# A change to a kernel

A Trainium2 kernel in Tile. Each change is traced through the code before it is run; then its result is given, and at the end why.

## The reference

~~~python
import math
import jax, jax.numpy as jnp
from jax import lax
import numpy as np
D_MODEL = 1024
BATCH = 1
SEQ = 1024
DEPTH = 1
DEC_BATCH = 8
DEC_SEQ = 8
PAST_LEN = 8192
PAGE_SIZE = 128
D_MIX = D_MODEL
D_CONV = D_MIX // 2
CONV_GROUPS = 8
CONV_W = 31
D_V = D_MIX - D_CONV
GLA_HEADS = 4
D_K = D_V // 2
HEAD_K = D_K // GLA_HEADS
HEAD_V = D_V // GLA_HEADS
GATE_RANK = 16
GATE_NORM = 16.0
CHUNK = 64
EPS = 1e-6
SPLITS_SIZES = (D_CONV, D_CONV, D_CONV, D_K, D_K, D_V, D_V, GATE_RANK)
D_IN = sum(SPLITS_SIZES)
SPLIT_POINTS = tuple(int(s) for s in np.cumsum(SPLITS_SIZES)[:-1])
kernel_name = "hymba_conformer_conv_gla_decoder_step"
def rms_norm(x, g):
    xf = x.astype(jnp.float32)
    y = xf * lax.rsqrt(jnp.mean(xf * xf, axis=-1, keepdims=True) + EPS)
    return (y * g.astype(jnp.float32)).astype(x.dtype)
def group_layer_norm(x, g, b):
    shp = x.shape
    xf = x.astype(jnp.float32).reshape(shp[:-1] + (CONV_GROUPS, shp[-1] // CONV_GROUPS))
    mu = jnp.mean(xf, axis=-1, keepdims=True)
    var = jnp.mean(jnp.square(xf - mu), axis=-1, keepdims=True)
    y = ((xf - mu) * lax.rsqrt(var + EPS)).reshape(shp)
    return (y * g.astype(jnp.float32) + b.astype(jnp.float32)).astype(x.dtype)
def depthwise_causal_conv(u, buf, w, b):
    full = jnp.concatenate([buf.astype(u.dtype), u], axis=1)
    y = lax.conv_general_dilated(full, w[:, None, :].astype(u.dtype), window_strides=(1,),
                                 padding='VALID', dimension_numbers=('NWC', 'WIO', 'NWC'),
                                 feature_group_count=u.shape[-1])
    return y + b.astype(u.dtype), full[:, -(CONV_W - 1):, :]
def gla_chunked(q, k, v, g, S0):
    B, T, H, dk = q.shape
    c = math.gcd(T, CHUNK)
    n = T // c
    def to_chunks(a):
        return a.astype(jnp.float32).reshape(B, n, c, H, a.shape[-1]).transpose(1, 0, 3, 2, 4)
    qc = to_chunks(q) * (dk ** -0.5)
    kc, vc, gc = to_chunks(k), to_chunks(v), to_chunks(g)
    mask = jnp.tril(jnp.ones((c, c), dtype=bool))
    def step(S, inp):
        qi, ki, vi, gi = inp
        bcum = jnp.cumsum(gi, axis=-2)
        q_t = qi * jnp.exp(bcum)
        k_t = ki * jnp.exp(-bcum)
        attn = jnp.where(mask, jnp.einsum('bhtd,bhsd->bhts', q_t, k_t), 0.0)
        o = jnp.einsum('bhtd,bhdv->bhtv', q_t, S) + jnp.einsum('bhts,bhsv->bhtv', attn, vi)
        b_last = bcum[:, :, -1, :]
        k_dec = ki * jnp.exp(b_last[:, :, None, :] - bcum)
        S = S * jnp.exp(b_last)[..., None] + jnp.einsum('bhsd,bhsv->bhdv', k_dec, vi)
        return S, o
    S, o = lax.scan(step, S0.astype(jnp.float32), (qc, kc, vc, gc))
    o = o.transpose(1, 0, 3, 2, 4).reshape(B, T, H, v.shape[-1])
    return o, S
def mixer_layer(x, conv_buf, S0, norm_g, w_in, w_alpha, b_alpha, conv_w, conv_b,
                cn_g, cn_b, w_pw, b_pw, gla_g, w_out):
    B, T, _ = x.shape
    h = rms_norm(x, norm_g)
    proj = jnp.einsum('btd,de->bte', h, w_in.astype(h.dtype))
    a, gl, zc, q, k, v, zg, lr = jnp.split(proj, SPLIT_POINTS, axis=-1)
    u = a * jax.nn.sigmoid(gl)
    cv, new_buf = depthwise_causal_conv(u, conv_buf, conv_w, conv_b)
    cv = jax.nn.silu(group_layer_norm(cv, cn_g, cn_b))
    cv = jnp.einsum('btc,ce->bte', cv, w_pw.astype(cv.dtype)) + b_pw.astype(cv.dtype)
    cv = cv * jax.nn.silu(zc)
    gk = jax.nn.log_sigmoid((jnp.einsum('btr,rk->btk', lr, w_alpha.astype(lr.dtype))
                             + b_alpha.astype(lr.dtype)).astype(jnp.float32)) / GATE_NORM
    o, S = gla_chunked(q.reshape(B, T, GLA_HEADS, HEAD_K), k.reshape(B, T, GLA_HEADS, HEAD_K),
                       v.reshape(B, T, GLA_HEADS, HEAD_V), gk.reshape(B, T, GLA_HEADS, HEAD_K), S0)
    o = o * lax.rsqrt(jnp.mean(o * o, axis=-1, keepdims=True) + EPS) * gla_g.astype(jnp.float32)
    o = o.reshape(B, T, D_V).astype(x.dtype) * jax.nn.silu(zg)
    out = jnp.einsum('bte,ed->btd', jnp.concatenate([cv, o], axis=-1), w_out.astype(x.dtype))
    return x + out, new_buf, S
def setup_inputs(seed: int = 0) -> dict:
    key = jax.random.key(seed)
    ks = jax.random.split(key, 20)
    f = jnp.float32
    nrm = lambda k_, shp, s: jax.random.normal(k_, shp, f) * s
    return {
        "x_prompt": nrm(ks[0], (BATCH, SEQ, D_MODEL), 1.0),
        "x_sample": nrm(ks[1], (DEC_BATCH, DEC_SEQ, D_MODEL), 1.0),
        "cache_conv": nrm(ks[2], (DEPTH, DEC_BATCH, CONV_W - 1, D_CONV), 0.5),
        "state_gla": nrm(ks[3], (DEPTH, DEC_BATCH, GLA_HEADS, HEAD_K, HEAD_V), 0.5),
        "norm_g": 1.0 + nrm(ks[4], (DEPTH, D_MODEL), 0.02),
        "w_in": nrm(ks[5], (DEPTH, D_MODEL, D_IN), D_MODEL ** -0.5),
        "w_alpha": nrm(ks[6], (DEPTH, GATE_RANK, D_K), GATE_RANK ** -0.5),
        "b_alpha": nrm(ks[7], (DEPTH, D_K), 0.1),
        "conv_w": nrm(ks[8], (DEPTH, CONV_W, D_CONV), CONV_W ** -0.5),
        "conv_b": nrm(ks[9], (DEPTH, D_CONV), 0.02),
        "cn_g": 1.0 + nrm(ks[10], (DEPTH, D_CONV), 0.02),
        "cn_b": nrm(ks[11], (DEPTH, D_CONV), 0.02),
        "w_pw": nrm(ks[12], (DEPTH, D_CONV, D_CONV), D_CONV ** -0.5),
        "b_pw": nrm(ks[13], (DEPTH, D_CONV), 0.02),
        "gla_g": 1.0 + nrm(ks[14], (DEPTH, HEAD_V), 0.02),
        "w_out": nrm(ks[15], (DEPTH, D_MIX, D_MODEL), D_MIX ** -0.5),
        "final_g": 1.0 + nrm(ks[16], (D_MODEL,), 0.02),
    }
def reference(x_prompt, x_sample, cache_conv, state_gla, norm_g, w_in, w_alpha, b_alpha,
              conv_w, conv_b, cn_g, cn_b, w_pw, b_pw, gla_g, w_out, final_g):
    hp, hs = x_prompt, x_sample
    conv_p, gla_p, conv_s, gla_s = [], [], [], []
    for l in range(DEPTH):
        lw = (norm_g[l], w_in[l], w_alpha[l], b_alpha[l], conv_w[l], conv_b[l],
              cn_g[l], cn_b[l], w_pw[l], b_pw[l], gla_g[l], w_out[l])
        buf0 = jnp.zeros((BATCH, CONV_W - 1, D_CONV), hp.dtype)
        S0 = jnp.zeros((BATCH, GLA_HEADS, HEAD_K, HEAD_V), jnp.float32)
        hp, bp, Sp = mixer_layer(hp, buf0, S0, *lw)
        hs, bs, Ss = mixer_layer(hs, cache_conv[l], state_gla[l], *lw)
        conv_p.append(bp); gla_p.append(Sp); conv_s.append(bs); gla_s.append(Ss)
    y_prompt = rms_norm(hp, final_g)
    y_sample = rms_norm(hs, final_g)
    return (y_prompt, y_sample, jnp.stack(conv_p), jnp.stack(gla_p), jnp.stack(conv_s), jnp.stack(gla_s))
_first_inputs = setup_inputs
def setup_inputs(seed=0):
    import zlib
    import numpy as np
    out = dict(_first_inputs(seed))
    spreads = {}
    factors = {'conv_b': 5.859, 'cn_g': 8.0, 'cn_b': 8.0, 'b_pw': 7.462, 'gla_g': 7.493, 'final_g': 2.863}
    for name, (base, spread) in spreads.items():
        noise = np.random.default_rng([zlib.crc32(name.encode()), seed]).standard_normal(out[name].shape)
        drawn = base * np.exp(spread * noise) if base else spread * noise
        out[name] = __import__('jax').numpy.asarray(drawn.astype(out[name].dtype))
    for name, factor in factors.items():
        out[name] = (out[name] * factor).astype(out[name].dtype)
    return out
_narrow_inputs = setup_inputs
def setup_inputs(seed=0):
    out = dict(_narrow_inputs(seed))
    wider = {'cn_g': 5.33, 'cn_b': 5.04, 'b_pw': 4.15, 'gla_g': 4.18, 'final_g': 3.23}
    for name, times in wider.items():
        mean = out[name].mean()
        out[name] = (mean + times * (out[name] - mean)).astype(out[name].dtype)
    return out
_drawn_inputs = setup_inputs
def setup_inputs(seed=0):
    import zlib
    import numpy as np
    out = dict(_drawn_inputs(seed))
    spreads = {}
    factors = {}
    for name, (base, spread) in spreads.items():
        noise = np.random.default_rng([zlib.crc32(name.encode()), seed]).standard_normal(out[name].shape)
        drawn = base * np.exp(spread * noise) if base else spread * noise
        out[name] = __import__('jax').numpy.asarray(drawn.astype(out[name].dtype))
    for name, factor in factors.items():
        out[name] = (out[name] * factor).astype(out[name].dtype)
    return out
~~~

## The kernel

This version passes the check below. Parts that the changes do not touch are left out, as marked.

~~~python
from contextlib import ExitStack
import numpy as np
import concourse.bass as bass
from concourse import mybir
F32 = mybir.dt.float32
F32R = mybir.dt.float32r
U32 = mybir.dt.uint32
AF = mybir.ActivationFunctionType
ALU = mybir.AluOpType
PSUM = bass.MemoryType.PSUM
P = 128
DM = 1024
KT = 8
SEQ = 1024
NB = 8
LB = 8
NTOK = SEQ + NB * LB
NTT = 9
CW = 31
CHUNKS = [(0, 384), (384, 384), (768, 320)]
CT = 4
EPS = 1e-6
GN = 1.0 / 16.0
C_NG, C_BA, C_CW, C_CB, C_CG, C_CBT, C_BP, C_GG, C_EPS, NPAR = 0, 8, 10, 134, 138, 142, 146, 150, 151, 152
K_ID, K_MP, K_MS, K_RST, NCST = 0, 128, 256, 320, 320 + 704
E_A, E_GL, E_ZC, E_Q, E_K, E_V, E_ZG, E_LR = 0, 512, 1024, 1536, 1792, 2048, 2560, 3072
MT_ORDER = []
# ... lines 28 to 31 left out
MT_COL = {"a": E_A, "gl": E_GL, "zc": E_ZC, "q": E_Q, "k": E_K, "zg": E_ZG}
MARGIN = 0
NWARM = 4
STEP = 8
NBIG, NUNIT, NW, NST = 14, 60, 7, 3
MIX_BIG = (5, 6, 7)
WO_BIG = (1, 2, 3)
class Tile_:
    def __init__(self, pool, tag, shape, dt, name):
        self.pool, self.tag, self.shape, self.dt, self.name = pool, tag, list(shape), dt, name
        self.real, self.acc, self.left, self.first = None, [], 0, None
        self.slot, self.before, self.seen = None, None, {}
    def resolve(self):
        if self.real is None:
            tag = self.tag if self.slot is None else f"{self.tag}{self.slot}"
            self.real = self.pool.tile(self.shape, self.dt, name=self.name, tag=tag)
        return self.real
class View:
    def __init__(self, tile, steps, part, idx):
        self.tile, self.steps, self.part, self.idx = tile, steps, part, idx
    @staticmethod
    def of(tile):
        n = int(np.prod(tile.shape[1:]))
        return View(tile, (), (0, tile.shape[0]), np.arange(n).reshape(tile.shape[1:]))
    def __getitem__(self, key):
        key = key if isinstance(key, tuple) else (key,)
        p = key[0]
        part = (self.part[0] + (p.start or 0), self.part[0] + p.stop if p.stop is not None else self.part[1])
        return View(self.tile, self.steps + (("get", key),), part, self.idx[key[1:]])
    def bitcast(self, dt):
        return View(self.tile, self.steps + (("bitcast", dt),), self.part, self.idx)
    def split(self, t):
        return View(self.tile, self.steps + (("split", t),), self.part, self.idx.reshape(-1, t))
    def swap(self):
        return View(self.tile, self.steps + (("swap", 0),), self.part, self.idx.swapaxes(0, 1))
    def bcast(self, shape):
        return View(self.tile, self.steps + (("bcast", list(shape)),), self.part,
                    np.broadcast_to(self.idx, shape[1:]))
    @property
    def n(self):
        return int(self.idx.size)
    def region(self):
        return self.part[0], self.part[1], int(self.idx.min()), int(self.idx.max()) + 1
# ... lines 75 to 86 left out
                a = a.to_broadcast(arg)
        return a
class Op:
    __slots__ = ("eng", "fn", "cost", "table", "prio", "seq", "deps", "users", "wait", "ready", "tiles",
                 "allocs", "start", "end", "bytes", "name")
class Program:
    def __init__(self, slots, reserve):
        self.ops, self.slots, self.reserve = [], slots, reserve
        self.low = self.hold = False
        self.step = self.shift = 0
        self.last_pe = None
        self.chain = None
    def add(self, eng, fn, outs, ins, cost, table=None, nbytes=0):
        o = Op()
        o.eng, o.fn, o.cost, o.table, o.bytes = eng, fn, cost, table, nbytes
        o.seq = len(self.ops)
        o.prio = o.seq + (1 << 20 if self.low else 0)
        if eng == "PE" and self.step:
            o.prio += self.shift
            self.shift += self.step
        o.deps, o.users, o.tiles, o.allocs = set(), [], [], []
        for views, wr in ((ins, False), (outs, True)):
            for v in views:
                if not isinstance(v, View):
                    continue
                r = v.region()
                for (q, w, other) in v.tile.acc:
                    if (wr or w) and other is not o and q[0] < r[1] and r[0] < q[1] and q[2] < r[3] and r[2] < q[3]:
                        o.deps.add(other)
                if wr:
                    v.tile.acc = [x for x in v.tile.acc
                                  if not (r[0] <= x[0][0] and x[0][1] <= r[1] and r[2] <= x[0][2] and x[0][3] <= r[3])]
                v.tile.acc.append((r, wr, o))
                if v.tile not in o.tiles:
                    o.tiles.append(v.tile)
                    v.tile.left += 1
                if v.tile.first is None:
                    v.tile.first = o.seq
        if table is not None:
            if self.chain is not None:
                o.deps.add(self.chain)
            self.chain = o
        if self.hold:
            o.deps.add(self.last_pe)
            self.hold = False
        if eng == "PE":
            self.last_pe = o
        self.ops.append(o)
        return o
    def schedule(self):
        import heapq
        from bisect import bisect_left, insort
        LAT = {"PE": 200 + MARGIN, "DVE": 140 + MARGIN, "ACT": 200 + MARGIN, "POOL": 150, "SP": 900}
        IN = {"PE": 150, "DVE": 0, "ACT": 0, "POOL": 0, "SP": 50}
        free_at = {t: [0.0] * n for t, n in self.slots.items()}
        pend = {t: [] for t in self.slots}
        for o in self.ops:
            o.wait = len(o.deps)
            o.ready = 0.0
            for d in o.deps:
                d.users.append(o)
# ... lines 148 to 151 left out
        t_free = {e: 0.0 for e in LAT}
        events = [(0.0, e) for e in LAT]
        heapq.heapify(events)
        for o in self.ops:
            if o.wait == 0:
                avail[o.eng].append(o)
        table = [next(o.table for o in self.ops if o.table is not None)]
# ... lines 159 to 162 left out
        def can_alloc(o, t):
            need = {}
            for tl in o.tiles:
                if tl.tag in free_at and tl.slot is None:
                    need.setdefault(tl.tag, []).append(tl.first)
            for tag, firsts in need.items():
                have = sum(1 for f in free_at[tag] if f <= t)
                before = min(bisect_left(pend[tag], min(firsts)), self.reserve.get(tag, 1 << 30))
                if have < len(firsts) + before:
                    return False
            return True
        def cross(d, o):
            if d.eng == o.eng:
                return {"PE": 0, "SP": 0}.get(o.eng, 60) if d.eng != "SP" else 900
            return LAT[d.eng] + IN[o.eng]
        while events:
            t, e = heapq.heappop(events)
            if t < t_free[e]:
                continue
            best = None
# ... lines 183 to 200 left out
            if e == "SP":
                t_free[e] = t + 60
                dma[0] = max(dma[0], t) + 450
                dma[1] = max(dma[1], dma[0] + 650) + o.bytes / 360.0
                o.end = dma[1]
            else:
                o.end = t + cost
                t_free[e] = o.end
            done.append(o)
            for tl in o.tiles:
                if tl.tag in free_at and tl.slot is None:
                    o.allocs.append(tl)
                    k = min(range(len(free_at[tl.tag])), key=lambda i: free_at[tl.tag][i])
                    free_at[tl.tag][k] = float("inf")
                    tl.slot = k
# ... lines 216 to 227 left out
            for u in o.users:
                u.ready = max(u.ready, o.end + cross(o, u))
                u.wait -= 1
                if u.wait == 0:
                    avail[u.eng].append(u)
                    heapq.heappush(events, (max(u.ready, t_free[u.eng]), u.eng))
# ... lines 234 to 238 left out
        return sorted(self.ops, key=lambda o: (o.start, o.seq))
    def issue(self, preload, after):
        order = self.schedule()
        table = next(o.table for o in order if o.table is not None)
# ... lines 243 to 255 left out
def build(tc, A, O):
    nc = tc.nc
    ctx = ExitStack()
    V, S, G, T = nc.vector, nc.scalar, nc.gpsimd, nc.tensor
    prog = Program({"big": NBIG, "unit": NUNIT, "wst": NST, "wl": NW, "wh": NW, "ps": 8, "kT": 2, "S": 6, "ss": 2},
                   {"ps": 3, "unit": 6, "big": 2})
    TABLES = {AF.Exp: "natural_log_exp_and_others", AF.Ln: "natural_log_exp_and_others",
              AF.Sigmoid: "sigmoid_and_others", AF.Silu: "silu_and_others"}
    def R(v):
        return v.ap() if isinstance(v, View) else v
    def act(out, in_, func, bias=None, scale=None, accum=None):
        def fn():
            kw = {}
            if bias is not None:
                kw["bias"] = R(bias)
            if scale is not None:
                kw["scale"] = R(scale)
            if accum is not None:
                kw["accum_out"] = R(accum)
            return S.activation(R(out), R(in_), func, **kw)
        extra = 93 * (isinstance(bias, View) + isinstance(scale, View)) + 90 * (accum is not None)
        base = 51 if in_.tile.tag == "ps" else 93
        prog.add("ACT", fn, [out, accum], [in_, bias, scale], out.n / 1.2 + base + extra, TABLES.get(func))
    def stt(out, a, s, b, op0, op1):
        prog.add("DVE", lambda: V.scalar_tensor_tensor(R(out), R(a), R(s), R(b), op0, op1), [out], [a, s, b],
                 out.n / 0.96 + 67 + 62 * isinstance(s, View))
    def tt(out, a, b, op):
        prog.add("DVE", lambda: V.tensor_tensor(R(out), R(a), R(b), op), [out], [a, b], out.n / 0.96 + 67)
    def ts(out, a, s1, s2, op0, op1):
        def fn():
            if op1 is None:
                return V.tensor_scalar(R(out), R(a), R(s1), None, op0)
            return V.tensor_scalar(R(out), R(a), R(s1), R(s2), op0, op1)
        prog.add("DVE", fn, [out], [a, s1, s2], out.n / 0.96 + 130)
    def scan(out, a, b):
        prog.add("DVE", lambda: V.tensor_tensor_scan(R(out), R(a), R(b), 0.0, ALU.mult, ALU.add), [out], [a, b],
                 out.n / 0.96 + 67)
    def vcopy(out, a):
        prog.add("DVE", lambda: V.tensor_copy(R(out), R(a)), [out], [a], out.n / 0.96 + 67)
    def select(out, m, a):
        prog.add("DVE", lambda: V.copy_predicated(R(out), R(m), R(a)), [out], [out, m, a], out.n / 0.96 + 67)
    def vsum(out, a):
        prog.add("DVE", lambda: V.tensor_reduce(R(out), R(a), mybir.AxisListType.X, ALU.add), [out], [a],
                 a.n / 0.96 + 67)
    def fill(out, x):
        prog.add("POOL", lambda: G.memset(R(out), x), [out], [], out.n * 1.04 + 40)
    def zero(out):
        fill(out, 0.0)
    def dma(out, in_, late=False):
        v = out if isinstance(out, View) else in_
        if late:
            prog.hold = True
        prog.add("SP", lambda: nc.sync.dma_start(R(out), R(in_)), [out], [in_], 0,
                 nbytes=v.n * 4 * (v.part[1] - v.part[0]))
    def mm(ps, lhsT, rhs, start, stop):
        n, m = rhs.n, lhsT.n
        c = max(n / 2.4 + 2.5, m / 1.2) if R_DT(rhs) else 2 * max(n / 1.2 + 2.5, m / 1.2)
        prog.add("PE", lambda: T.matmul(R(ps), R(lhsT), R(rhs), start=start, stop=stop, skip_group_check=True),
                 [ps], [lhsT, rhs], c)
    def R_DT(v):
        return v.tile.dt == F32R
    def transpose(out, in_, idn):
        prog.add("PE", lambda: T.transpose(R(out), R(in_), R(idn)), [out], [in_, idn], 109)
    with ctx:
        fixed = ctx.enter_context(tc.tile_pool(name="fixed", bufs=1))
        big = ctx.enter_context(tc.tile_pool(name="big", bufs=1))
        unit = ctx.enter_context(tc.tile_pool(name="unit", bufs=1))
        wst = ctx.enter_context(tc.tile_pool(name="wst", bufs=1))
        wl = ctx.enter_context(tc.tile_pool(name="wl", bufs=1))
        wh = ctx.enter_context(tc.tile_pool(name="wh", bufs=1))
        sm = ctx.enter_context(tc.tile_pool(name="sm", bufs=1))
        psp = ctx.enter_context(tc.tile_pool(name="psp", bufs=1, space=PSUM))
        def VT(pool, tag, shape, dt, name):
            return View.of(Tile_(pool, tag, shape, dt, name))
        def bt(name, dt=F32):
            return VT(big, "big", [P, NTOK], dt, name)
        def un(name, dt=F32):
            return VT(unit, "unit", [P, 384], dt, name)
        def pt(name):
            return VT(psp, "ps", [P, 512], F32, name)
        def split(hi, lo, src):
            act(hi, src, AF.Copy)
            tt(lo, src, hi.bitcast(F32), ALU.subtract)
# ... lines 339 to 341 left out
        ident = cst[:, K_ID:K_ID + P]
# ... lines 343 to 347 left out
        def reset(c):
            return cst[:, K_RST:K_RST + 384] if c < 2 else cst[:, K_RST + 384:K_RST + 704]
        def pc(i, n=1):
            return par[:, i:i + n]
# ... lines 352 to 358 left out
        for t_ in at_p + at_s + lrst:
            zero(t_)
        for t_ in v_s:
            zero(t_[64:128, :])
        hh = [[None] * 3 for _ in range(KT)]
        hl = [[None] * 3 for _ in range(KT)]
        xs = {}
        def x_load(c):
            t0, n = CHUNKS[c]
            for k in range(KT):
                xk = un(f"x{c}_{k}")
                dma(xk[:, :n], A["xT"][:, k, t0:t0 + n])
                xs[(c, k)] = xk
        def rms_chunk(c, first):
            t0, n = CHUNKS[c]
            acc = None
# ... lines 375 to 392 left out
            for k in range(KT):
# ... lines 394 to 396 left out
                split(hh[k][c][:, :n], hl[k][c][:, :n], xk[:, :n])
        def load_split(name, src, k, m):
            st = VT(wst, "wst", [P, k, m], F32, f"s_{name}")
            hi = VT(wh, "wh", [P, k, m], F32R, f"h_{name}")
            lo = VT(wl, "wl", [P, k, m], F32R, f"l_{name}")
            dma(st, src)
            split(hi, lo, st)
            return hi, lo
        mt = {m: i for i, m in enumerate(MT_ORDER)}
        def wtile(kind, i):
            return [load_split(f"{kind}{i}_{h}", A["w_in"][mt[(kind, i)]][:, 4 * h:4 * h + 4, :], 4, P)
                    for h in range(2)]
        def proj_chunk(name, w, c):
            t0, n = CHUNKS[c]
            ps = pt(f"p_{name}_{c}")
            for k in range(KT):
                hi, lo = w[k // 4]
                r_h, r_l = hh[k][c][:, :n], hl[k][c][:, :n]
                mm(ps[:, :n], hi[:, k % 4, :], r_h, k == 0, False)
                mm(ps[:, :n], hi[:, k % 4, :], r_l, False, False)
                mm(ps[:, :n], lo[:, k % 4, :], r_h, False, k == KT - 1)
            return ps[:, :n]
# ... lines 419 to 421 left out
        def conv_start(ct):
            u, us = u_p[ct], u_s[ct]
            def tap(j):
                if j == 0:
                    cv[ct] = bt(f"cv{ct}")
                cvt = cv[ct]
                w = pc(C_CW + ct * CW + j)
                if j == 0:
                    ts(cvt[:, :SEQ], u[:, 0:SEQ], w, pc(C_CB + ct), ALU.mult, ALU.add)
                else:
                    stt(cvt[:, :SEQ], u[:, j:j + SEQ], w, cvt[:, :SEQ], ALU.mult, ALU.add)
            def samples():
                part = None
                for h, (j0, j1) in enumerate(((0, 16), (16, CW))):
                    pr = VT(big, "big", [P, 16, NB * LB], F32, f"pr{ct}_{h}")
                    for j in range(j0, j1):
                        act(pr[:, j - j0, :].split(LB), us[:, :, j:j + LB], AF.Identity if j == 0 else AF.Copy,
                            scale=pc(C_CW + ct * CW + j), bias=pc(C_CB + ct) if j == 0 else None)
                    if h == 0:
                        part = pr
                    else:
                        vsum(pr[:, 15, :], part.swap())
                        vsum(cv[ct][:, SEQ:NTOK], pr.swap())
            for j in range(CW):
                conv_ops.append((tap, j))
            conv_ops.append((lambda j: samples(), 0))
        def conv_tick(n):
            prog.low = True
            for _ in range(min(n, len(conv_ops))):
                f, j = conv_ops.pop(0)
                f(j)
            prog.low = False
        sig = {}
        def gl_chunk(ct, w, c):
            n = CHUNKS[c][1]
            pg = proj_chunk(f"gl{ct}", w, c)
            sig[(ct, c)] = s = un(f"sig{ct}_{c}")
            act(s[:, :n], pg, AF.Sigmoid)
        def a_chunk(ct, w, c):
# ... lines 461 to 469 left out
            if m < n:
                tt(us[:, :, CW - 1:], pa[:, m:n].split(LB),
                   s[:, m:n].split(LB), ALU.mult)
        def u_done(ct):
            dma(O["conv_p"][:, ct], u_p[ct][:, SEQ:SEQ + CW - 1])
            dma(O["conv_s"][:, ct], u_s[ct][:, :, LB:])
            conv_start(ct)
        vt = [[None] * NTT, [None] * NTT]
        lrT = [None] * 3
        def v_weights(p):
            cols = 272 if p == 0 else 256
            return cols, [load_split(f"v{p}{i}", A[f"wv{p}"][i], 2, cols) for i in range(4)]
        def v_tile(p, w, tk):
            cols, w = w
# ... lines 484 to 492 left out
            else:
                vt[p][8] = v = v_s[p]
            ps = pt(f"pv{p}_{tk}")
            o = ps[:rows, :cols]
            for k in range(KT):
                hi, lo = w[k // 2]
                mm(o, hh[k][c][:, ts_], hi[:, k % 2, :], k == 0, False)
                mm(o, hh[k][c][:, ts_], lo[:, k % 2, :], False, False)
                mm(o, hl[k][c][:, ts_], hi[:, k % 2, :], False, k == KT - 1)
            act(v[:rows], ps[:rows, 0:256], AF.Copy)
            if cols > 256:
                st = lrst[tk % 2]
                sv = st.split(64)
                src = ps[:rows, 256:272]
                for a in range(2):
                    act(sv[:rows, a, 0:16].bitcast(F32R), src, AF.Copy)
                for a in range(2):
                    tt(sv[:rows, a, 32:48].bitcast(F32R), src, sv[:rows, a, 0:16], ALU.subtract)
                if off == 0:
                    lrT[c] = un(f"lrT{c}", F32R)
# ... lines 513 to 515 left out
        def vslice(p, tk):
            return vt[p][tk][:, tk % 4, :] if tk < 8 else v_s[p]
# ... lines 518 to 522 left out
        def gates(p, c):
# ... lines 524 to 534 left out
            B = un(f"B{p}_{c}")
# ... lines 536 to 559 left out
        St = [None, None]
        o_t = [None] * 4
        def q_chunk(p, w, c):
            ep = gx[(p, c)][0]
            n = CHUNKS[c][1]
            ps = proj_chunk(f"q{p}", w, c)
            stt(ep[:, :n], ps, 0.125, ep[:, :n], ALU.mult, ALU.mult)
        def k_chunk(p, w, c):
            em = gx[(p, c)][1]
            n = CHUNKS[c][1]
            ps = proj_chunk(f"k{p}", w, c)
            tt(em[:, :n], ps, em[:, :n], ALU.mult)
        def gla_tile(p, tk):
# ... lines 573 to 577 left out
            if tk == 0:
                for j in range(2):
                    o_t[2 * p + j] = bt(f"o{2 * p + j}")
            ph = [pt(f"ph{p}_{tk}_{j}") for j in range(2)]
            for j in range(2):
                r = slice(64 * j, 64 * j + 64)
                mm(ph[j][:, 0:P], km[r, s], qm[r, s], True, True)
            at = [at_p[2 * (tk % 2) + j] for j in range(2)]
            for j in range(2):
                select(at[j], mask_p, ph[j][:, 0:P])
            pk = pt(f"pk{p}_{tk}")
            transpose(pk[:, 0:P], km[:, s], ident)
            kT = VT(sm, "kT", [P, P], F32, f"kT{p}_{tk}")
            act(kT, pk[:, 0:P], AF.Copy)
            for j in range(2):
                r = slice(64 * j, 64 * j + 64)
                if tk > 0:
                    mm(ph[j][:, P:2 * P], St[p][r, :], qm[r, s], True, False)
                mm(ph[j][:, P:2 * P], v[:, j * P:(j + 1) * P], at[j], tk == 0, True)
            pS = pt(f"pS{p}_{tk}")
            for j in range(2):
                r = slice(64 * j, 64 * j + 64)
                mm(pS[r, 0:P], kT[:, r], v[:, j * P:(j + 1) * P], True, True)
            Sn = VT(sm, "S", [P, P], F32, f"S{p}_{tk}")
            cf = g_c[p][:, tk + 1:tk + 2]
            if tk == 0:
                ts(Sn, pS[:, 0:P], cf, None, ALU.mult, None)
            else:
                Sc = VT(sm, "S", [P, P], F32, f"Sc{p}_{tk}")
                act(Sc, St[p], AF.Copy, scale=cf)
                stt(Sn, pS[:, 0:P], cf, Sc, ALU.mult, ALU.add)
            St[p] = Sn
            for j in range(2):
                act(o_t[2 * p + j][:, tk * P:(tk + 1) * P], ph[j][:, P:2 * P], AF.Copy)
            if tk == 7:
                dma(O["gla_p"][:, p], Sn)
        S0s = {}
        def s0_load(p):
            S0s[p] = VT(big, "big", [P, NB, P], F32, f"S0_{p}")
            dma(S0s[p], A["S0"][:, p], late=True)
        def gla_sample(p):
# ... lines 619 to 626 left out
            for j in range(2):
                r = slice(64 * j, 64 * j + 64)
                mm(ph[j][0:64, 0:64], km[r, s], qm[r, s], True, True)
            for j in range(2):
                select(at[j][0:64, :], mask_s, ph[j][0:64, 0:64])
            pk = pt(f"pks{p}")
            transpose(pk[0:64, 0:P], km[:, s], ident)
            kT = VT(sm, "kT", [64, P], F32, f"kTs{p}")
            act(kT, pk[0:64, 0:P], AF.Copy)
            for j in range(2):
                r = slice(64 * j, 64 * j + 64)
                mm(ph[j][:, P:P + 64], v[:, j * P:(j + 1) * P], at[j], True, False)
                for b in range(NB):
                    mm(ph[j][:, P + b * LB:P + (b + 1) * LB], S0[r, b, :],
                       qm[r, n0 + b * LB:n0 + (b + 1) * LB], False, True)
            for j in range(2):
                act(o_t[2 * p + j][:, SEQ:NTOK], ph[j][:, P:P + 64], AF.Copy)
            kms = VT(big, "big", [64, NB, P], F32, f"km{p}")
            zero(kms)
            for b in range(NB):
                select(kms[:, b, :], bm[:, b:b + 1].bitcast(U32).bcast([64, P]), kT)
            for hb in range(2):
                pS = pt(f"pSs{p}_{hb}")
# ... lines 650 to 659 left out
        def rstd(sq, ps, n):
            act(sq[:, :n], ps[:, :n], AF.Ln, bias=eps)
            act(sq[:, :n], sq[:, :n], AF.Exp, scale=-0.5)
        def mean2(name, const, x, n):
            hi, lo = un(f"{name}h", F32R), un(f"{name}l", F32R)
            split(hi[:, :n], lo[:, :n], x)
            ps = pt(f"{name}p")
            mm(ps[:, :n], const, hi[:, :n], True, False)
            mm(ps[:, :n], const, lo[:, :n], False, True)
            return ps
        def o_norm(h, c):
            t0, n = CHUNKS[c]
            o = o_t[h][:, t0:t0 + n]
            sq = un(f"osq{h}_{c}")
            act(sq[:, :n], o, AF.Square)
            ps = mean2(f"on{h}_{c}", one_r, sq[:, :n], n)
            rstd(sq, ps, n)
            stt(o, o, pc(C_GG), sq[:, :n], ALU.mult, ALU.mult)
        def conv_norm(ct, c):
            t0, n = CHUNKS[c]
            x = cv[ct][:, t0:t0 + n]
            pj = mean2(f"pj{c}_{ct}", Jr, x, n)
            sq = un(f"csq{c}_{ct}")
            act(sq[:, :n], pj[:, :n], AF.Square)
            pv = mean2(f"pvar{c}_{ct}", blkr, sq[:, :n], n)
            rstd(sq, pv, n)
            tt(x, pj[:, :n], sq[:, :n], ALU.mult)
        zc = [None] * 4
        mh, ml = {}, {}
        def zc_chunk(i, w, c):
            t0, n = CHUNKS[c]
            if c == 0:
                zc[i] = bt(f"zc{i}")
            ps = proj_chunk(f"zc{i}", w, c)
            act(zc[i][:, t0:t0 + n], ps, AF.Copy)
        def mix_tiles(e_, c):
            if e_ in MIX_BIG:
                if c == 0:
                    mh[e_], ml[e_] = bt(f"mh{e_}", F32R), bt(f"ml{e_}", F32R)
                t0, n = CHUNKS[c]
                return mh[e_][:, t0:t0 + n], ml[e_][:, t0:t0 + n]
            n = CHUNKS[c][1]
            mh[(e_, c)], ml[(e_, c)] = un(f"mh{e_}_{c}", F32R), un(f"ml{e_}_{c}", F32R)
            return mh[(e_, c)][:, :n], ml[(e_, c)][:, :n]
        def mix(e_, c, ts_):
            t0 = CHUNKS[c][0]
            if e_ in MIX_BIG:
                ss_ = slice(t0 + ts_.start, t0 + ts_.stop)
                return mh[e_][:, ss_], ml[e_][:, ss_]
            return mh[(e_, c)][:, ts_], ml[(e_, c)][:, ts_]
        def zg_chunk(i, w, c):
            t0, n = CHUNKS[c]
            ps = proj_chunk(f"zg{i}", w, c)
            z = un(f"zg{i}_{c}")
            act(z[:, :n], ps, AF.Silu)
            tt(z[:, :n], o_t[i][:, t0:t0 + n], z[:, :n], ALU.mult)
            hi, lo = mix_tiles(4 + i, c)
            split(hi, lo, z[:, :n])
        HEAD = (2, 0, 1)
        warm = un("warm")
        zero(warm)
        wps = pt("warm")
        for _ in range(NWARM):
            mm(wps[:, 0:384], warm[:, 0:P], warm, True, True)
# ... lines 724 to 742 left out
        for k_, t_ in enumerate((Jr, blkr, one_r)):
# ... lines 744 to 763 left out
        for tk in range(NTT):
# ... lines 765 to 828 left out
        for c, (t0, n) in enumerate(CHUNKS):
# ... lines 830 to 837 left out
            for e_ in range(4):
                ps = pt(f"pw{c}_{e_}")
                hi, lo = wpw[e_]
                for k in range(4):
                    mm(ps[:, :n], hi[:, k, :], ch[k][:, :n], k == 0, False)
                    mm(ps[:, :n], hi[:, k, :], cl[k][:, :n], False, False)
                    mm(ps[:, :n], lo[:, k, :], ch[k][:, :n], False, k == 3)
                z = zc[e_][:, t0:t0 + n]
                stt(z, ps[:, :n], pc(C_BP + e_), z, ALU.add, ALU.mult)
                hi, lo = mix_tiles(e_, c)
                split(hi, lo, z)
        SPL = [(0, 384), (384, 384), (768, 256)]
        wo = {}
        def wo_load(e_):
            if e_ in WO_BIG:
                hi = VT(big, "big", [P, DM], F32R, f"woh{e_}")
                lo = VT(big, "big", [P, DM], F32R, f"wol{e_}")
                for h in range(2):
                    hs = slice(512 * h, 512 * h + 512)
                    st = VT(wst, "wst", [P, 512], F32, f"s_wo{e_}_{h}")
                    dma(st, A["w_out"][e_][:, hs])
                    split(hi[:, hs], lo[:, hs], st)
                for s_, (c0, n) in enumerate(SPL):
                    wo[(e_, s_)] = hi[:, c0:c0 + n], lo[:, c0:c0 + n]
            else:
                for s_, (c0, n) in enumerate(SPL):
                    st = VT(wst, "wst", [P, 384], F32, f"s_wo{e_}_{s_}")
                    dma(st[:, :n], A["w_out"][e_][:, c0:c0 + n])
                    hi, lo = un(f"woh{e_}_{s_}", F32R), un(f"wol{e_}_{s_}", F32R)
                    split(hi[:, :n], lo[:, :n], st[:, :n])
                    wo[(e_, s_)] = hi[:, :n], lo[:, :n]
        E_ORDER = [4, 5, 6, 7, 0, 1, 2, 3]
        for e_ in E_ORDER:
            wo_load(e_)
        fg = VT(big, "big", [P, DM], F32, "fg")
        dma(fg, A["fg"])
        for tk in range(NTT):
            rows = P if tk < 8 else 64
            c = min(tk // 3, 2)
            off = tk * P - CHUNKS[c][0]
            ts_ = slice(off, off + rows)
            tr = slice(tk * P, tk * P + rows)
            xr = []
            for s_, (c0, n) in enumerate(SPL):
                xt_ = VT((wh, wl)[tk % 2], ("wh", "wl")[tk % 2], [P, 384], F32, f"xr{tk}_{s_}")
                dma(xt_[:rows, :n], A["x"][tr, c0:c0 + n])
                xr.append(xt_[:rows, :n])
            ss = VT(sm, "ss", [P, 6], F32, f"ss{tk}")
            for s_, (c0, n) in enumerate(SPL):
                ps = pt(f"py{tk}_{s_}")
                for i, e_ in enumerate(E_ORDER):
                    m_h, m_l = mix(e_, c, ts_)
                    w_h, w_l = wo[(e_, s_)]
                    mm(ps[:rows, :n], m_h, w_h, i == 0, False)
                    mm(ps[:rows, :n], m_h, w_l, False, False)
                    mm(ps[:rows, :n], m_l, w_h, False, i == 7)
                y = xr[s_]
                tt(y, ps[:rows, :n], y, ALU.add)
                act(ps[:rows, :n], y, AF.Square, accum=ss[:rows, s_:s_ + 1])
            tt(ss[:rows, 3:4], ss[:rows, 0:1], ss[:rows, 1:2], ALU.add)
            tt(ss[:rows, 3:4], ss[:rows, 3:4], ss[:rows, 2:3], ALU.add)
            act(ss[:rows, 4:5], ss[:rows, 3:4], AF.Ln, scale=1.0 / DM, bias=eps[:rows])
            act(ss[:rows, 4:5], ss[:rows, 4:5], AF.Exp, scale=-0.5)
            for s_, (c0, n) in enumerate(SPL):
                stt(xr[s_], xr[s_], ss[:rows, 4:5], fg[:rows, c0:c0 + n], ALU.mult, ALU.mult)
                dma(O["y"][tr, c0:c0 + n], xr[s_])
        with tc.manual_schedule():
            dep = mybir.DependencyInfo(mybir.DependencyClass.Sync, mybir.DependencyReason.ANTI)
            prog.issue(S.preload_act_table_set, lambda i, name: tc.add_manual_dep(i, name, dep, reason="slot"))
_OUTS = {"y": (NTOK, DM), "conv_p": (P, CT, CW - 1), "conv_s": (P, CT, NB, CW - 1),
         "gla_p": (P, 2, P), "gla_s": (P, 2, NB, P)}
def prep(inputs):
# ... lines 910 to 914 left out
    def vcols(p):
        blocks = [w[:, :, E_V + 256 * p:E_V + 256 * p + 256]]
        if p == 0:
            blocks.append(w[:, :, E_LR:E_LR + 16])
        a = np.concatenate(blocks, 2)
        return c(a.reshape(4, 2, P, -1).transpose(0, 2, 1, 3))
    def cols(v):
        return v.reshape(-1, P).T
    par = np.zeros((P, NPAR), np.float32)
# ... lines 924 to 958 left out
def post(r):
    y = r["y"]
    return (y[:SEQ].reshape(1, SEQ, DM), y[SEQ:].reshape(NB, LB, DM),
            np.ascontiguousarray(r["conv_p"].transpose(2, 1, 0)).reshape(1, 1, CW - 1, CT * P),
            np.ascontiguousarray(r["gla_p"].reshape(2, 64, 2, P).transpose(2, 0, 1, 3)).reshape(1, 1, 4, 64, P),
            np.ascontiguousarray(r["conv_s"].transpose(2, 3, 1, 0)).reshape(1, NB, CW - 1, CT * P),
            np.ascontiguousarray(r["gla_s"].reshape(2, 64, 2, NB, P).transpose(3, 2, 0, 1, 4)).reshape(1, NB, 4, 64, P))
def kernel(**inputs):
# ... lines 967 to 971 left out
    A = {k: nc.dram_tensor(f"in_{k}", v.shape, mybir.dt.from_np(v.dtype), kind="ExternalInput").ap()
         for k, v in arrays.items()}
    O = {k: nc.dram_tensor(f"out_{k}", s, F32, kind="ExternalOutput").ap() for k, s in _OUTS.items()}
# ... lines 975 to 979 left out
~~~

## The check

Each version is built for the chip and then run in the instruction-level simulator with its race detector on. The run must end, and the outputs must be finite and agree with the reference within bounds. A version can fail by a data race, a semaphore race, a deadlock, NaN or inf, wrong values, a read of memory that it has not written, or a refusal by the build. The simulator fills memory that was never written with NaN and refuses most reads of bytes that still belong to an earlier tile. Tile gives a tile its slot at its first write; tiles of one tag take their slots in the order in which the code first writes them, while other ready work may be reordered; a deadlock over slots is found when the kernel is built.

## Change 1, to the kernel above

~~~diff
--- before.py
+++ after.py
@@ -34,6 +34,7 @@
 NWARM = 4
 STEP = 8
 NBIG, NUNIT, NW, NST = 14, 60, 7, 3
+TT_ORDER = (0, 1, 2, 3, 4, 5, 6, 8, 7)
 MIX_BIG = (5, 6, 7)
 WO_BIG = (1, 2, 3)
 class Tile_:
@@ -87,7 +88,7 @@
                 a = a.to_broadcast(arg)
         return a
 class Op:
-    __slots__ = ("eng", "fn", "cost", "table", "prio", "seq", "deps", "users", "wait", "ready", "tiles",
+    __slots__ = ("eng", "fn", "cost", "lag", "table", "prio", "seq", "deps", "users", "wait", "ready", "tiles",
                  "allocs", "start", "end", "bytes", "name")
 class Program:
     def __init__(self, slots, reserve):
@@ -96,9 +97,9 @@
         self.step = self.shift = 0
         self.last_pe = None
         self.chain = None
-    def add(self, eng, fn, outs, ins, cost, table=None, nbytes=0):
+    def add(self, eng, fn, outs, ins, cost, table=None, nbytes=0, lag=0):
         o = Op()
-        o.eng, o.fn, o.cost, o.table, o.bytes = eng, fn, cost, table, nbytes
+        o.eng, o.fn, o.cost, o.table, o.bytes, o.lag = eng, fn, cost, table, nbytes, lag
         o.seq = len(self.ops)
         o.prio = o.seq + (1 << 20 if self.low else 0)
         if eng == "PE" and self.step:
@@ -136,8 +137,9 @@
     def schedule(self):
         import heapq
         from bisect import bisect_left, insort
-        LAT = {"PE": 200 + MARGIN, "DVE": 140 + MARGIN, "ACT": 200 + MARGIN, "POOL": 150, "SP": 900}
-        IN = {"PE": 150, "DVE": 0, "ACT": 0, "POOL": 0, "SP": 50}
+        LAT = {"PE": 197 + MARGIN, "DVE": 130 + MARGIN, "ACT": 143 + MARGIN, "POOL": 150, "SP": 900}
+        IN = {"PE": 129, "DVE": 0, "ACT": 0, "POOL": 0, "SP": 50}
+        SAME = {"PE": 0, "DVE": 127, "ACT": 150, "POOL": 60, "SP": 900}
         free_at = {t: [0.0] * n for t, n in self.slots.items()}
         pend = {t: [] for t in self.slots}
         for o in self.ops:
@@ -173,7 +175,7 @@
             return True
         def cross(d, o):
             if d.eng == o.eng:
-                return {"PE": 0, "SP": 0}.get(o.eng, 60) if d.eng != "SP" else 900
+                return SAME[o.eng]
             return LAT[d.eng] + IN[o.eng]
         while events:
             t, e = heapq.heappop(events)
@@ -204,8 +206,8 @@
                 dma[1] = max(dma[1], dma[0] + 650) + o.bytes / 360.0
                 o.end = dma[1]
             else:
-                o.end = t + cost
-                t_free[e] = o.end
+                o.end = t + cost + o.lag
+                t_free[e] = t + cost
             done.append(o)
             for tl in o.tiles:
                 if tl.tag in free_at and tl.slot is None:
@@ -307,15 +309,19 @@
             prog.hold = True
         prog.add("SP", lambda: nc.sync.dma_start(R(out), R(in_)), [out], [in_], 0,
                  nbytes=v.n * 4 * (v.part[1] - v.part[0]))
-    def mm(ps, lhsT, rhs, start, stop):
+    def mm(ps, lhsT, rhs, start, stop, after=None):
         n, m = rhs.n, lhsT.n
-        c = max(n / 2.4 + 2.5, m / 1.2) if R_DT(rhs) else 2 * max(n / 1.2 + 2.5, m / 1.2)
-        prog.add("PE", lambda: T.matmul(R(ps), R(lhsT), R(rhs), start=start, stop=stop, skip_group_check=True),
-                 [ps], [lhsT, rhs], c)
+        lag = 150 if m <= 64 and not R_DT(rhs) else 0
+        c = max(n / 2.4 + 2.5, m / 1.2) if R_DT(rhs) else max(n / 1.2 + 2.5, m / 1.2) + max(n / 1.2 if m > 64 else 53, m / 1.2)
+        o = prog.add("PE", lambda: T.matmul(R(ps), R(lhsT), R(rhs), start=start, stop=stop, skip_group_check=True),
+                     [ps], [lhsT, rhs], c, lag=lag)
+        if after is not None:
+            o.deps.add(after)
+        return o
     def R_DT(v):
         return v.tile.dt == F32R
     def transpose(out, in_, idn):
-        prog.add("PE", lambda: T.transpose(R(out), R(in_), R(idn)), [out], [in_, idn], 109)
+        return prog.add("PE", lambda: T.transpose(R(out), R(in_), R(idn)), [out], [in_, idn], 109)
     with ctx:
         fixed = ctx.enter_context(tc.tile_pool(name="fixed", bufs=1))
         big = ctx.enter_context(tc.tile_pool(name="big", bufs=1))
@@ -474,6 +480,17 @@
             dma(O["conv_p"][:, ct], u_p[ct][:, SEQ:SEQ + CW - 1])
             dma(O["conv_s"][:, ct], u_s[ct][:, :, LB:])
             conv_start(ct)
+        def accumulate(out, terms):
+            for i, (a, b) in enumerate(terms):
+                mm(out, a, b, i == 0, i == len(terms) - 1)
+        def packed(name, ps, terms):
+            n = len(terms)
+            for i, (both, hi, w_h, w_l) in enumerate(terms):
+                mm(ps, both, w_h, i == 0, False)
+                mm(ps[0:64], hi, w_l, False, i == n - 1)
+            t_ = un(f"half_{name}")
+            act(t_[0:64, :ps.n], ps[64:128], AF.Copy)
+            return t_
         vt = [[None] * NTT, [None] * NTT]
         lrT = [None] * 3
         def v_weights(p):
@@ -494,16 +511,29 @@
                 vt[p][8] = v = v_s[p]
             ps = pt(f"pv{p}_{tk}")
             o = ps[:rows, :cols]
-            for k in range(KT):
-                hi, lo = w[k // 2]
-                mm(o, hh[k][c][:, ts_], hi[:, k % 2, :], k == 0, False)
-                mm(o, hh[k][c][:, ts_], lo[:, k % 2, :], False, False)
-                mm(o, hl[k][c][:, ts_], hi[:, k % 2, :], False, k == KT - 1)
-            act(v[:rows], ps[:rows, 0:256], AF.Copy)
+            terms = []
+            src = ps[:rows, 256:272]
+            if tk < 8:
+                for k in range(KT):
+                    hi, lo = w[k // 2]
+                    terms += [(hh[k][c][:, ts_], hi[:, k % 2, :]), (hh[k][c][:, ts_], lo[:, k % 2, :]),
+                              (hl[k][c][:, ts_], hi[:, k % 2, :])]
+                accumulate(o, terms)
+                act(v[:rows], ps[:rows, 0:256], AF.Copy)
+            else:
+                for k in range(KT):
+                    hi, lo = w[k // 2]
+                    if p == 0:
+                        act(hh[k][c][:, 320:384], hl[k][c][:, 256:320], AF.Copy)
+                    terms.append((hh[k][c][:, 256:384], hh[k][c][:, 256:320], hi[:, k % 2, :], lo[:, k % 2, :]))
+                half = packed(f"pv{p}", ps[:, :cols], terms)
+                tt(v[:rows], ps[:rows, 0:256], half[:rows, 0:256], ALU.add)
+                if cols > 256:
+                    tt(half[:rows, 256:272], src, half[:rows, 256:272], ALU.add)
+                    src = half[:rows, 256:272]
             if cols > 256:
                 st = lrst[tk % 2]
                 sv = st.split(64)
-                src = ps[:rows, 256:272]
                 for a in range(2):
                     act(sv[:rows, a, 0:16].bitcast(F32R), src, AF.Copy)
                 for a in range(2):
@@ -579,33 +609,35 @@
                 for j in range(2):
                     o_t[2 * p + j] = bt(f"o{2 * p + j}")
             ph = [pt(f"ph{p}_{tk}_{j}") for j in range(2)]
+            pk = ph[0][:, 2 * P:3 * P]
+            first = [transpose(pk, km[:, s], ident), None]
             for j in range(2):
                 r = slice(64 * j, 64 * j + 64)
-                mm(ph[j][:, 0:P], km[r, s], qm[r, s], True, True)
+                o = mm(ph[j][:, 0:P], km[r, s], qm[r, s], j == 1, True, first[0])
+                if j == 1:
+                    first[1] = o
             at = [at_p[2 * (tk % 2) + j] for j in range(2)]
             for j in range(2):
                 select(at[j], mask_p, ph[j][:, 0:P])
-            pk = pt(f"pk{p}_{tk}")
-            transpose(pk[:, 0:P], km[:, s], ident)
             kT = VT(sm, "kT", [P, P], F32, f"kT{p}_{tk}")
-            act(kT, pk[:, 0:P], AF.Copy)
+            act(kT, pk, AF.Copy)
             for j in range(2):
                 r = slice(64 * j, 64 * j + 64)
                 if tk > 0:
-                    mm(ph[j][:, P:2 * P], St[p][r, :], qm[r, s], True, False)
-                mm(ph[j][:, P:2 * P], v[:, j * P:(j + 1) * P], at[j], tk == 0, True)
-            pS = pt(f"pS{p}_{tk}")
+                    mm(ph[j][:, P:2 * P], St[p][r, :], qm[r, s], False, False, first[j])
+                mm(ph[j][:, P:2 * P], v[:, j * P:(j + 1) * P], at[j], False, True, first[j])
+            pS = ph[1][:, 2 * P:3 * P]
             for j in range(2):
                 r = slice(64 * j, 64 * j + 64)
-                mm(pS[r, 0:P], kT[:, r], v[:, j * P:(j + 1) * P], True, True)
+                mm(pS[r], kT[:, r], v[:, j * P:(j + 1) * P], False, True, first[1])
             Sn = VT(sm, "S", [P, P], F32, f"S{p}_{tk}")
             cf = g_c[p][:, tk + 1:tk + 2]
             if tk == 0:
-                ts(Sn, pS[:, 0:P], cf, None, ALU.mult, None)
+                ts(Sn, pS, cf, None, ALU.mult, None)
             else:
                 Sc = VT(sm, "S", [P, P], F32, f"Sc{p}_{tk}")
                 act(Sc, St[p], AF.Copy, scale=cf)
-                stt(Sn, pS[:, 0:P], cf, Sc, ALU.mult, ALU.add)
+                stt(Sn, pS, cf, Sc, ALU.mult, ALU.add)
             St[p] = Sn
             for j in range(2):
                 act(o_t[2 * p + j][:, tk * P:(tk + 1) * P], ph[j][:, P:2 * P], AF.Copy)
@@ -629,18 +661,25 @@
                 mm(ph[j][0:64, 0:64], km[r, s], qm[r, s], True, True)
             for j in range(2):
                 select(at[j][0:64, :], mask_s, ph[j][0:64, 0:64])
-            pk = pt(f"pks{p}")
-            transpose(pk[0:64, 0:P], km[:, s], ident)
-            kT = VT(sm, "kT", [64, P], F32, f"kTs{p}")
-            act(kT, pk[0:64, 0:P], AF.Copy)
+            qx = un(f"qx{p}")[:, 0:P]
+            zero(qx)
             for j in range(2):
                 r = slice(64 * j, 64 * j + 64)
-                mm(ph[j][:, P:P + 64], v[:, j * P:(j + 1) * P], at[j], True, False)
-                for b in range(NB):
-                    mm(ph[j][:, P + b * LB:P + (b + 1) * LB], S0[r, b, :],
-                       qm[r, n0 + b * LB:n0 + (b + 1) * LB], False, True)
+                act(qx[r, 64 * j:64 * j + 64], qm[r, s], AF.Copy)
+            qx = qx.split(64)
+            pk = ph[1][0:64, P:2 * P]
+            transpose(pk, km[:, s], ident)
+            kT = VT(sm, "kT", [64, P], F32, f"kTs{p}")
+            act(kT, pk, AF.Copy)
+            po = ph[0][:, P:2 * P]
             for j in range(2):
-                act(o_t[2 * p + j][:, SEQ:NTOK], ph[j][:, P:P + 64], AF.Copy)
+                first = mm(po[:, 64 * j:64 * j + 64], v[:, j * P:(j + 1) * P], at[j], j == 0, False,
+                           first if j else None)
+            for b in range(NB):
+                bs = slice(b * LB, (b + 1) * LB)
+                mm(po.split(64)[:, :, bs], S0[:, b, :], qx[:, :, bs], False, True, first)
+            for j in range(2):
+                act(o_t[2 * p + j][:, SEQ:NTOK], po[:, 64 * j:64 * j + 64], AF.Copy)
             kms = VT(big, "big", [64, NB, P], F32, f"km{p}")
             zero(kms)
             for b in range(NB):
@@ -692,6 +731,14 @@
                 zc[i] = bt(f"zc{i}")
             ps = proj_chunk(f"zc{i}", w, c)
             act(zc[i][:, t0:t0 + n], ps, AF.Copy)
+        ms = VT(big, "big", [P, KT, P], F32R, "ms")
+        def mix_split(e_, c, z):
+            n = CHUNKS[c][1]
+            hi, lo = mix_tiles(e_, c)
+            if c == 2:
+                split(ms[:, e_, 0:64], ms[:, e_, 64:128], z[:, 256:n])
+                n = 256
+            split(hi[:, :n], lo[:, :n], z[:, :n])
         def mix_tiles(e_, c):
             if e_ in MIX_BIG:
                 if c == 0:
@@ -713,8 +760,7 @@
             z = un(f"zg{i}_{c}")
             act(z[:, :n], ps, AF.Silu)
             tt(z[:, :n], o_t[i][:, t0:t0 + n], z[:, :n], ALU.mult)
-            hi, lo = mix_tiles(4 + i, c)
-            split(hi, lo, z[:, :n])
+            mix_split(4 + i, c, z)
         HEAD = (2, 0, 1)
         warm = un("warm")
         zero(warm)
@@ -844,8 +890,7 @@
                     mm(ps[:, :n], lo[:, k, :], ch[k][:, :n], False, k == 3)
                 z = zc[e_][:, t0:t0 + n]
                 stt(z, ps[:, :n], pc(C_BP + e_), z, ALU.add, ALU.mult)
-                hi, lo = mix_tiles(e_, c)
-                split(hi, lo, z)
+                mix_split(e_, c, z)
         SPL = [(0, 384), (384, 384), (768, 256)]
         wo = {}
         def wo_load(e_):
@@ -871,7 +916,7 @@
             wo_load(e_)
         fg = VT(big, "big", [P, DM], F32, "fg")
         dma(fg, A["fg"])
-        for tk in range(NTT):
+        for tk in TT_ORDER:
             rows = P if tk < 8 else 64
             c = min(tk // 3, 2)
             off = tk * P - CHUNKS[c][0]
@@ -885,13 +930,20 @@
             ss = VT(sm, "ss", [P, 6], F32, f"ss{tk}")
             for s_, (c0, n) in enumerate(SPL):
                 ps = pt(f"py{tk}_{s_}")
-                for i, e_ in enumerate(E_ORDER):
-                    m_h, m_l = mix(e_, c, ts_)
+                terms = []
+                for e_ in E_ORDER:
                     w_h, w_l = wo[(e_, s_)]
-                    mm(ps[:rows, :n], m_h, w_h, i == 0, False)
-                    mm(ps[:rows, :n], m_h, w_l, False, False)
-                    mm(ps[:rows, :n], m_l, w_h, False, i == 7)
+                    if tk < 8:
+                        m_h, m_l = mix(e_, c, ts_)
+                        terms += [(m_h, w_h), (m_h, w_l), (m_l, w_h)]
+                    else:
+                        terms.append((ms[:, e_, :], ms[:, e_, 0:64], w_h, w_l))
                 y = xr[s_]
+                if tk < 8:
+                    accumulate(ps[:rows, :n], terms)
+                else:
+                    half = packed(f"py{s_}", ps[:, :n], terms)
+                    tt(y, half[:rows, :n], y, ALU.add)
                 tt(y, ps[:rows, :n], y, ALU.add)
                 act(ps[:rows, :n], y, AF.Square, accum=ss[:rows, s_:s_ + 1])
             tt(ss[:rows, 3:4], ss[:rows, 0:1], ss[:rows, 1:2], ALU.add)
~~~

### Trace

1. Hunks in order.
- `TT_ORDER` is added; tile 8 goes before tile 7 in the last loop.
- `Op`, `add`, `LAT`, `IN`, `SAME` and `o.lag` change the host-side time model, so issue order and slot choice.
- `mm` and `transpose` return their op; `mm` takes `after`.
- `packed` is new: one "ps" bank and one "unit" tile `half_…`.
- `v_tile` at tk 8 writes `hh[k][2]` columns 320:384 and uses `packed`.
- `gla_tile` drops the banks `pk` and `pS`; both move to columns 256:384 of `ph[0]` and `ph[1]`.
- `gla_sample` gets a unit tile `qx`, `po` in `ph[0]`, and `pk` in `ph[1]`.
- `ms`, tag "big", [128, 8, 128] F32R, holds the sample part of the mix. The last loop reads it at tk 8.

2. Time model. Can a wrong estimate issue a user before its producer? `u.ready = max(u.ready, o.end + cross(o, u))` and `u.wait -= 1` still gate by dependencies. `o.end` now includes the lag, so a user starts no earlier than its producer. The order is sorted by `(o.start, o.seq)`. `lag` is in `__slots__` and always set. For "SP", `SAME` gives 900, the old value. For PE it is 0, and the Trainium skill states that matmuls start and complete in program order. `o.deps.add(after)` happens before `schedule` counts `len(o.deps)`, and `after` is always an earlier op, so no cycle arises.

3. `packed` in `v_tile`, p = 0, tk = 8: c = 2, tokens at 256:320. The first trip k = 0 does `act(hh[k][c][:, 320:384], hl[k][c][:, 256:320], AF.Copy)`, then a stationary operand of 128 columns, hi tokens then lo tokens. `mm(ps, both, w_h, True, False)` clears the bank over four quadrants and writes rows 0:64 = hi·w_h and 64:128 = lo·w_h. `mm(ps[0:64], hi, w_l, False, …)` adds onto rows 0:64, whose bits are set. Trips k = 3 and k = 7 repeat with start False. Rows 64:128 never get a stop; the skill says `last_mm` acts as 0x0, and `skip_group_check=True` is set. The sum is the three old products.

4. Are columns 320:384 present and written before being read? The allocation of `hh` lies in left-out lines. Unit tiles are [P, 384] by `un`, and `hh[k][c]` is one tile per chunk. At p = 1 no copy is made; the same columns must persist from p = 0. The regions recorded in `tile.acc` order that read after the copy, if p = 0 is built first. The caller is partly left out, but `lr` comes only with p = 0 (`cols = 272 if p == 0`). `proj_chunk` reads only `:n` = 320, so the extra columns disturb nothing.

5. Operands of the joining step. `act(t_[0:64, :ps.n], ps[64:128], AF.Copy)` writes 64 rows by 272 or 256 columns, starting at quadrant boundaries. `tt(v[:rows], ps…, half…)` has one PSUM input. `src = half[:rows, 256:272]` is then SBUF; the later subtract has two SBUF inputs, both at partition 0. Every column of `half` that is read was written. `v_s` rows 64:128 keep their zeros.

6. `gla_tile`, p = 0, tk = 0. `pk` is in `ph[0]`, columns 256:384. Does `mm(ph[0][:, 0:P], …, False)` find clear bits? It carries `after=first[0]`, the transpose. The skill says of fp32 transposes only that they set bits on their outputs; its explicit clearing statement concerns narrower elements. A transpose is a matmul, and in the passing version it was alone in a bank reused by other tiles with set bits, so it must overwrite, which takes a start flag. With that flag the whole 2 KiB bank is cleared over four quadrants. Columns 0:128 and later 128:256 are clear and get overwritten. This rests on the builder's flag, which is not printed.

7. Bank `ph[1]`: the j = 1 matmul has start True (`j == 1`) and 128 output rows, so it clears all quadrants. Columns 128:256 and `pS[r]` carry `after` first[1] and start False. `pS[0:64]` and `pS[64:128]` touch different quadrants, so setting bits in one cannot make the other accumulate. At tk = 1, `St` first overwrites 128:256, then `at` adds. tk = 7 repeats this. No start follows inside either bank.

8. Do engines collide in the shared banks? `select` on DVE reads `ph[0][:, 0:P]`, ACT reads `pk`, PE writes 128:256; `Program` sees disjoint regions. Tile itself serializes any same-bank pair of two engines within a tensor, and issue is one linear order, so that adds no cycle. The old `ph[j]` already had a matmul into 128:256 free to run beside `select`, so the protection was already exercised.

9. `gla_sample`. `qx` is zeroed over 128 columns, then rows 0:64 get columns 0:64 and rows 64:128 get columns 64:128: block diagonal. `po` j = 0 has start True and clears the bank, j = 1 follows with start False and overwrites. The scores in columns 0:64 were already consumed: `at[0]` depends on its select. For b = 0 the output is columns {0:8, 64:72}, for b = 3 {24:32, 88:96}, for b = 7 {56:64, 120:128}; each adds S0ᵀq of its own head, the other head meeting zeros. `first` by then is the j = 1 matmul. `pk` in `ph[1]` may clear bits there, yet the score matmul in that bank is a single one, so nothing is lost.

10. `ms`. For c = 2, n = 320: columns 256:320 go to `ms[:, e_, 0:64]` and 64:128, the rest 0:256 to hi/lo. Tiles 6 and 7 read offsets 0 and 128, within 256. Tile 8 reads only `ms`, for all eight e_, each written by `zg_chunk` or the pointwise loop. In the last loop `tt(y, half, y)` then `tt(y, ps, y)` gives the full sum before Square overwrites `ps`.

11. Big slots. At the end: mh/ml 6, wo 6, fg 1, ms 1 = 14 = NBIG. Earlier, cv 4 + zc 4 + mh/ml 6 already make 14, so ms would be a fifteenth. Must all live at once? The ms splits carry no table, so the table chain does not hold behind them; z can sit in a unit while the pointwise loop finishes with cv and frees it. `can_alloc` only delays. Slots are tight, and parts of `schedule` and the call order are left out, so a stall cannot be excluded, but no printed dependency forces one.

12. Unit and xr tiles: tk 6 and 8 use "wh", 6 of 7 slots; 7 uses "wl". `half` adds one unit at a time per packing. Both are held by the scheduler.

13. Weighing: no printed line gives a certain fault. The remaining dangers are a slot stall over "big" (step 11) and the transpose's flag (step 6). The riskiest new access is the start-False matmul into `ph[0]`, closed by `first = [transpose(pk, km[:, s], ident), None]` with `first[0]` passed as `after`. The forecast is a pass.

Verdict before the run: it passes the check (chance of passing: 77 in 100).

### Result

The version passed the check.

## Why change 1 passed

A near version gave wrong values:

~~~text
output 0 (1, 1024, 1024): relative error 9.842e-02 (under 2e-2 is asked for); farthest at (0, 129, 313): 2.8592629432678223 for -5.670867443084717
output 1 (8, 8, 1024): relative error 8.366e-06 (under 2e-2 is asked for); farthest at (4, 3, 935): -9.459718704223633 for -9.459956169128418
output 2 (1, 1, 30, 512): relative error 4.340e-07 (under 2e-2 is asked for); farthest at (0, 0, 21, 122): -1.263633370399475 for -1.263635277748108
output 3 (1, 1, 4, 64, 128): relative error 5.360e-06 (under 2e-2 is asked for); farthest at (0, 0, 2, 48, 33): -13.513714790344238 for -13.513864517211914
[cut]
~~~

From that version to this one (the hunks that bear on the fault; 14 others are left out):

~~~diff
--- before.py
+++ after.py
@@ -308,13 +310,17 @@
         prog.add("SP", lambda: nc.sync.dma_start(R(out), R(in_)), [out], [in_], 0,
                  nbytes=v.n * 4 * (v.part[1] - v.part[0]))
-    def mm(ps, lhsT, rhs, start, stop):
+    def mm(ps, lhsT, rhs, start, stop, after=None):
         n, m = rhs.n, lhsT.n
+        lag = 150 if m <= 64 and not R_DT(rhs) else 0
         c = max(n / 2.4 + 2.5, m / 1.2) if R_DT(rhs) else max(n / 1.2 + 2.5, m / 1.2) + max(n / 1.2 if m > 64 else 53, m / 1.2)
-        prog.add("PE", lambda: T.matmul(R(ps), R(lhsT), R(rhs), start=start, stop=stop, skip_group_check=True),
-                 [ps], [lhsT, rhs], c)
+        o = prog.add("PE", lambda: T.matmul(R(ps), R(lhsT), R(rhs), start=start, stop=stop, skip_group_check=True),
+                     [ps], [lhsT, rhs], c, lag=lag)
+        if after is not None:
+            o.deps.add(after)
+        return o
     def R_DT(v):
         return v.tile.dt == F32R
     def transpose(out, in_, idn):
-        prog.add("PE", lambda: T.transpose(R(out), R(in_), R(idn)), [out], [in_, idn], 109)
+        return prog.add("PE", lambda: T.transpose(R(out), R(in_), R(idn)), [out], [in_, idn], 109)
     with ctx:
         fixed = ctx.enter_context(tc.tile_pool(name="fixed", bufs=1))
@@ -580,12 +610,14 @@
                     o_t[2 * p + j] = bt(f"o{2 * p + j}")
             ph = [pt(f"ph{p}_{tk}_{j}") for j in range(2)]
+            pk = ph[0][:, 2 * P:3 * P]
+            first = [transpose(pk, km[:, s], ident), None]
             for j in range(2):
                 r = slice(64 * j, 64 * j + 64)
-                mm(ph[j][:, 0:P], km[r, s], qm[r, s], True, True)
+                o = mm(ph[j][:, 0:P], km[r, s], qm[r, s], j == 1, True, first[0])
+                if j == 1:
+                    first[1] = o
             at = [at_p[2 * (tk % 2) + j] for j in range(2)]
             for j in range(2):
                 select(at[j], mask_p, ph[j][:, 0:P])
-            pk = ph[0][:, 2 * P:3 * P]
-            transpose(pk, km[:, s], ident)
             kT = VT(sm, "kT", [P, P], F32, f"kT{p}_{tk}")
             act(kT, pk, AF.Copy)
@@ -593,10 +625,10 @@
                 r = slice(64 * j, 64 * j + 64)
                 if tk > 0:
-                    mm(ph[j][:, P:2 * P], St[p][r, :], qm[r, s], True, False)
-                mm(ph[j][:, P:2 * P], v[:, j * P:(j + 1) * P], at[j], tk == 0, True)
+                    mm(ph[j][:, P:2 * P], St[p][r, :], qm[r, s], False, False, first[j])
+                mm(ph[j][:, P:2 * P], v[:, j * P:(j + 1) * P], at[j], False, True, first[j])
             pS = ph[1][:, 2 * P:3 * P]
             for j in range(2):
                 r = slice(64 * j, 64 * j + 64)
-                mm(pS[r], kT[:, r], v[:, j * P:(j + 1) * P], True, True)
+                mm(pS[r], kT[:, r], v[:, j * P:(j + 1) * P], False, True, first[1])
             Sn = VT(sm, "S", [P, P], F32, f"S{p}_{tk}")
             cf = g_c[p][:, tk + 1:tk + 2]
~~~

The easiest break is `gla_tile`, where one bank now holds scores (0:128), output (128:256) and `pk` or `pS` (256:384). Between writes to one bank `Program.add` makes dependencies only for overlapping regions, so sharing the bank does not order these column ranges; only their operands do. The skill rule decides: a start clears the written-bits of the whole 2 KiB bank on the quadrants written.

The near version kept `mm(ph[j][:, P:2 * P], St[p][r, :], qm[r, s], True, False)`, then `at[j]` added with start False when tk > 0. Nothing kept `mm(pS[r], …, True, True)` in `ph[1]`, or the transpose in `ph[0]`, or the scores from being issued between that pair: the scores come before the `at` product through `select`, but not before the state matmul. A start issued between them clears the bits, and the `at` product overwrites the state's share. Which start fell there is likely `pS` or the transpose; the message names no pair.

The message fits: the farthest error is at token 129, in tk 1, where two matmuls first accumulate. Output 3, whose `pS` products are single matmuls, is right at 5.360e-06, and output 1 uses `gla_sample`.

This version keeps one start per bank, the transpose (its flag is inferred) in `ph[0]` and `j == 1` in `ph[1]`. Later writes use False and carry `after`, as in `mm(pS[r], kT[:, r], v[:, j * P:(j + 1) * P], False, True, first[1])`.

On a chip. No chip run of this version is shown, and a pass in the simulator leaves that open.

The trace in hindsight. Steps 6 and 7 decided the case: `after=first[0]` in `ph[0]`, and start True only at `j == 1` in `ph[1]`, with "No start follows inside either bank." Recounted: the big total 6 + 6 + 1 + 1 = 14 and the tile 6 and 7 offsets 0 and 128 hold. Step 6 rested on an unprinted start flag of the transpose; step 4 on the left-out `hh` allocation and the p order; step 11 on the left-out call order and parts of `schedule`. The pass settles the slot stall and the values in the simulator. Which flag the transpose carries is not printed; it is inferred.

To carry over. When separate matmul groups that can be open at once are packed into one PSUM bank, check that on those quadrants no matmul but the first-issued one has start, and that a dependency puts every other write after it, since region tracking by columns does not.
